# A change to a kernel

A Trainium2 kernel in Tile. Each change is traced through the code before it is run; then its result is given, and at the end why.

## The inputs

From the reference program:

~~~python
D_MODEL = 1024
BATCH = 1
SEQ = 2048
DEPTH = 1
GLA_HEADS = 4
GLA_WIDTH = 512
GLA_DV = GLA_WIDTH // GLA_HEADS
GLA_DK = GLA_DV // 2
GLA_KEY = GLA_HEADS * GLA_DK
GATE_RANK = 16
GATE_NORMALIZER = 16.0
GLA_CHUNK = 64
SG_GROUPS = 4
SG_WIDTH = 512
SG_CH = SG_WIDTH // SG_GROUPS
SG_CHUNK = 128
MIX_WIDTH = GLA_WIDTH + SG_WIDTH
D_FF = -(-8 * D_MODEL // (3 * 256)) * 256
NORM_EPS = 1e-5
W_Q = GLA_KEY
W_K = GLA_KEY
W_V = GLA_WIDTH
W_GLR = GATE_RANK
W_GOUT = GLA_WIDTH
W_SU = SG_WIDTH
W_SV = SG_WIDTH
IN_COLS = W_Q + W_K + W_V + W_GLR + W_GOUT + W_SU + W_SV
SPLITS = (W_Q,
          W_Q + W_K,
          W_Q + W_K + W_V,
          W_Q + W_K + W_V + W_GLR,
          W_Q + W_K + W_V + W_GLR + W_GOUT,
          W_Q + W_K + W_V + W_GLR + W_GOUT + W_SU)
kernel_name = "gla_sgu_parallel_hybrid_block"
_first_inputs = setup_inputs
_narrow_inputs = setup_inputs
~~~

The reference program's inputs, by name, type and shape:

~~~text
x: float32 [1, 2048, 1024]
norm1_w: float32 [1, 1024]
w_in: float32 [1, 1024, 2576]
w_gate_up: float32 [1, 16, 256]
b_gate_up: float32 [1, 256]
gla_norm_w: float32 [1, 128]
sg_ln_w: float32 [1, 4, 128]
sg_ln_b: float32 [1, 4, 128]
sg_w_s: float32 [1, 4, 128, 128]
sg_b_s: float32 [1, 4, 128]
w_out: float32 [1, 1024, 1024]
norm2_w: float32 [1, 1024]
w_ffn_gate: float32 [1, 1024, 2816]
w_ffn_up: float32 [1, 1024, 2816]
w_ffn_down: float32 [1, 2816, 1024]
final_norm_w: float32 [1024]
~~~

## The kernel

This version passes the check below. Parts that the changes do not touch are left out, as marked.

~~~python
from contextlib import ExitStack
import concourse.bass as bass
import concourse.tile as tile
from concourse import mybir
from concourse.masks import make_identity
from concourse._compat import with_exitstack
F32 = mybir.dt.float32
F32R = mybir.dt.float32r
I32 = mybir.dt.int32
BF16 = mybir.dt.bfloat16
AF = mybir.ActivationFunctionType
ALU = mybir.AluOpType
P = 128
D = 1024
T = 2048
NB = 512
TT = NB // P
KD = D // P
HEADS = 4
DK = 64
DV = 128
RANK = 16
CH = 64
DFF = 2816
NF = DFF // P
EPS = 1e-5
C_V, C_GLR, C_GOUT, C_SU, C_SV = 512, 1024, 1040, 1552, 2064
@with_exitstack
def hybrid_block(ctx, tc, x, norm1_w, w_in, w_gate_up, b_gate_up, gla_norm_w, sg_ln_w, sg_ln_b,
                 sg_w_s, sg_b_s, w_out, norm2_w, w_ffn_gate, w_ffn_up, w_ffn_down, final_norm_w, out):
    nc = tc.nc
    x2, o2 = x[0], out[0]
    w_in, w_out, w_g, w_u, w_d = w_in[0], w_out[0], w_ffn_gate[0], w_ffn_up[0], w_ffn_down[0]
    const = ctx.enter_context(tc.tile_pool(name="const", bufs=1))
    big = ctx.enter_context(tc.tile_pool(name="big", bufs=16))
    rawp = ctx.enter_context(tc.tile_pool(name="rawp", bufs=3))
    wp = ctx.enter_context(tc.tile_pool(name="wp", bufs=8))
    nwp = ctx.enter_context(tc.tile_pool(name="nwp", bufs=2))
    tp = ctx.enter_context(tc.tile_pool(name="tp", bufs=7))
    sm = ctx.enter_context(tc.tile_pool(name="sm", bufs=4))
    psp = ctx.enter_context(tc.tile_pool(name="psp", bufs=8, space=bass.MemoryType.PSUM))
    dram = ctx.enter_context(tc.tile_pool(name="dram", bufs=1, space=bass.MemoryType.DRAM))
    def ps():
        return psp.tile([P, 512], F32, name="ps", tag="ps")
    def bigt(dt, name):
        return big.tile([P, 4, 512], dt, name=name, tag="big")
    def tpt(name, dt=F32):
        return tp.tile([P, 512], dt, name=name, tag="tp")
    def f32(ap):
        return ap.bitcast(F32)
    bg = []
    def tick():
        for g in list(bg):
            if next(g, bg) is bg:
                bg.remove(g)
    def finish(g):
        while g in bg:
            if next(g, bg) is bg:
                bg.remove(g)
    def start(g):
        bg.append(g)
        return g
    half = const.tile([P, 4], F32, name="half")
    nc.vector.memset(half, -0.5)
    ident = const.tile([P, P], F32, name="ident")
    make_identity(nc, ident)
    def norm_w(w):
        t = nwp.tile([P, D], F32, name="nw", tag="nw")
        nc.sync.dma_start(t, w.partition_broadcast(P))
        return t
    def split(hi, lo, src):
        nc.scalar.copy(hi, src)
        nc.vector.tensor_tensor(lo, src, f32(hi), ALU.subtract)
    def view(pool, dt, name, a, b):
        t = pool.tile([P, 1024], dt, name=name, tag="slot")
        return t[:, :a * b].rearrange("p (a b) -> p a b", b=b)
    def load_w(srcs, a, b):
        raw = view(rawp, F32, "raw", a, b)
        o = 0
        for s in srcs:
            nc.sync.dma_start(raw[:, :, o:o + s.shape[2]], s)
            o += s.shape[2]
        hi, lo = view(wp, F32R, "whi", a, b), view(wp, F32R, "wlo", a, b)
        split(hi, lo, raw)
        return hi, lo
    def mm3(o, l, r, first, last):
        (lh, ll), (rh, rl) = l, r
        nc.tensor.matmul(o, lhsT=ll, rhs=rh, start=first, stop=False)
        nc.tensor.matmul(o, lhsT=lh, rhs=rl, start=False, stop=False)
        nc.tensor.matmul(o, lhsT=lh, rhs=rh, start=False, stop=last)
    def rsq(dst, ss, n, k):
        nc.vector.tensor_scalar(dst, ss, 1.0 / n, EPS, ALU.mult, ALU.add)
        nc.gpsimd.tensor_tensor(dst, dst, half[:, :k], ALU.pow)
    def row_rstd(src):
        junk = tp.tile([P, D], BF16, name="junk", tag="tp")
        st = sm.tile([P, 2], F32, name="st")
        nc.scalar.activation(junk, src, AF.Square, accum_out=st[:, 0:1])
        rsq(st[:, 1:2], st[:, 0:1], D, 1)
        return st[:, 1:2]
    class Act:
        def __init__(self, nk, name):
            self.nk = nk
            n = (nk + 3) // 4
            self.hi = [bigt(F32R, f"{name}h{i}") for i in range(n)]
            self.lo = [bigt(F32R, f"{name}l{i}") for i in range(n)]
        def __call__(self, k, a=0, b=NB):
            return self.hi[k // 4][:, k % 4, a:b], self.lo[k // 4][:, k % 4, a:b]
        def row(self, k, n=1):
            s = slice(k % 4, k % 4 + n)
            return self.hi[k // 4][:, s, :], self.lo[k // 4][:, s, :]
        def put(self, i, t, src):
            s = slice(t * P, (t + 1) * P)
            split(self.hi[i][:, :, s], self.lo[i][:, :, s], src.rearrange("p (a b) -> p a b", b=P))
    def row_tiles(u):
        return [u[t // 2].rearrange("p a b -> p (a b)")[:, (t % 2) * D:(t % 2 + 1) * D] for t in range(TT)]
    def norm_prep(src, w, xs=None):
        if xs is None:
            xs = rawp.tile([P, D], F32, name="xs", tag="slot")
        nc.vector.scalar_tensor_tensor(xs, src, row_rstd(src), w, ALU.mult, ALU.mult)
        return xs
    def norm_put(put, t, xs):
        for i in range(2):
            pt = ps()
            for k in range(4):
                nc.tensor.transpose(pt[:, k * P:(k + 1) * P], xs[:, (4 * i + k) * P:(4 * i + k + 1) * P], ident)
            put(i, t, pt)
    def dma_x(src, blk, ts=range(TT), hx=None):
        hx = hx or row_tiles([bigt(F32, f"hx{i}") for i in range(2)])
        for t in ts:
            r = blk * NB + t * P
            nc.sync.dma_start(hx[t], src[r:r + P, :])
        return hx
    def norm_rows(hx, put, w, xs=None):
        u = bigt(F32, "xsu").rearrange("p (c a) b -> p c (a b)", c=2)
        if xs is None:
            yield
            xs = norm_prep(hx[0], w, u[:, 0])
        for t in range(TT):
            nxt = norm_prep(hx[t + 1], w, u[:, (t + 1) % 2]) if t + 1 < TT else None
            yield
            norm_put(put, t, xs)
            xs = nxt
    def tok_load(w, col_list, k0, kk):
        return load_w([w[k0 * P:(k0 + kk) * P, c0:c0 + c].rearrange("(k p) c -> p k c", p=P) for c0, c in col_list], kk,
                      sum(c for _, c in col_list))
    def tok_group(w, col_list, act, ks=2, order=None, outer=False, done=None, before=None, ws=None, hook=None, pre=None):
        n = sum(c for _, c in col_list)
        order = order or list(range(0, act.nk, ks))
        acc = [None] * TT
        def load(k0):
            return tok_load(w, col_list, k0, min(ks, act.nk - k0))
        def products(t, k0, hi, lo):
            if acc[t] is None:
                acc[t] = ps()
            for j in range(hi.shape[1]):
                mm3(acc[t][:, :n], act(k0 + j, t * P, (t + 1) * P), (hi[:, j, :], lo[:, j, :]),
                    k0 == order[0] and j == 0, k0 == order[-1] and j == hi.shape[1] - 1)
        if outer:
            ws = ws or [load(k0) for k0 in order]
            for t in range(TT):
                for k0, (hi, lo) in zip(order, ws):
                    if hook:
                        hook(t, k0)
                    products(t, k0, hi, lo)
                done(t, acc[t])
                tick()
        else:
            for k0 in order:
                if before and k0 in before:
                    finish(before[k0])
                hi, lo = pre.pop(k0) if pre and k0 in pre else load(k0)
                for t in range(TT):
                    products(t, k0, hi, lo)
                    if k0 == order[-1]:
                        done(t, acc[t])
                tick()
    def col_load(w, c0):
        return [load_w([w[k0 * P:(k0 + 4) * P, c0:c0 + 2 * P].rearrange("(k p) c -> p k c", p=P)], 4, 2 * P) for k0 in (0, 4)]
    def col_pair(ws, act, a=0, b=NB):
        acc = [ps(), ps()]
        for i, (hi, lo) in enumerate(ws):
            for k in range(4):
                for c in range(2):
                    cs = slice(c * P, (c + 1) * P)
                    mm3(acc[c][:, :b - a], (hi[:, k, cs], lo[:, k, cs]), act(4 * i + k, a, b), i + k == 0, i == 1 and k == 3)
            tick()
        return acc
    hx = dma_x(x2, 0, [0])
    n1w = norm_w(norm1_w[0])
    xs0 = norm_prep(hx[0], n1w)
    first_cols = [(C_SV, 256), (C_GLR, RANK)]
    first_w = [tok_load(w_in, first_cols, k0, min(3, KD - k0)) for k0 in range(0, KD, 3)]
    dma_x(x2, 0, range(1, TT), hx)
    nT = Act(KD, "nT")
    g_n1 = norm_rows(hx, nT.put, n1w, xs0)
    next(g_n1)
    next(g_n1)
    start(g_n1)
    gnw = const.tile([P, DV], F32, name="gnw")
    nc.sync.dma_start(gnw, gla_norm_w[0].partition_broadcast(P))
    carry = const.tile([P, NB // CH, CH], F32, name="carry")
    nc.vector.memset(carry, 1.0)
    nc.vector.memset(carry[:, :, 0:1], 0.0)
    ones = tpt("ones")[:, :P]
    nc.vector.memset(ones, 1.0)
    keep = const.tile([P, P], F32, name="keep")
    nc.gpsimd.affine_select(keep, ones, [[1, P]], ALU.is_ge, 0.0, base=0, channel_multiplier=-1)
    nc.vector.memset(keep[0:CH, CH:P], 0.0)
    keep_i = keep.bitcast(I32)
    hd = dram.tile([T, D], F32, name="hd")
    ad = [dram.tile([7, NF // 2, P, NB], F32, name=f"ad{i}") for i in range(2)]
    td = dram.tile([4, NF // 2, P, 512], F32, name="td")
    bd = dram.tile([2, P, 4, NB], F32, name="bd")
    LR = 96
    wup = const.tile([LR, 2 * P], F32R, name="wup")
    glr = const.tile([P, TT, LR], F32, name="glr")
    nc.gpsimd.memset(glr, 0.0)
    wsT = const.tile([P, 4, P], F32, name="wsT")
    sgb = const.tile([P, 4, P], F32, name="sgb")
    cols = const.tile([P, 6], F32, name="cols")
    bgc, lnwc = cols[:, 0:2], cols[:, 2:6]
    def constants():
        wraw = tpt("wupraw")
        nc.gpsimd.memset(wraw[:LR, :2 * P], 0.0)
        for r in range(3):
            nc.sync.dma_start(wraw[32 * r:32 * r + RANK, :2 * P], w_gate_up[0])
        nc.scalar.copy(wup, wraw[:LR, :2 * P])
        nc.vector.tensor_tensor(wup[64:LR], wraw[64:LR, :2 * P], f32(wup[64:LR]), ALU.subtract)
        vecs = tpt("vecs")[:6, :P]
        nc.sync.dma_start(vecs[0:2], b_gate_up.rearrange("o (t p) -> (o t) p", p=P))
        nc.sync.dma_start(vecs[2:6], sg_ln_w[0])
        lnb_bc = tp.tile([P, 4, P], F32, name="lnb_bc", tag="tp")
        bs_bc = tp.tile([1, 4, P], F32, name="bs_bc", tag="tp")
        nc.sync.dma_start(lnb_bc, sg_ln_b[0].partition_broadcast(P))
        nc.sync.dma_start(bs_bc, sg_b_s[0].unsqueeze(0))
        raws = []
        for i in range(2):
            wraw = tpt("wraw").rearrange("p (a b) -> p a b", b=P)
            for j in range(2):
                nc.sync.dma_start(wraw[:, 2 * j], sg_w_s[0, 2 * i + j])
                nc.gpsimd.affine_select(wraw[:, 2 * j + 1], wraw[:, 2 * j], [[-1, P]], ALU.is_ge, 0.0, base=0, channel_multiplier=1)
                raws.append(wraw[:, 2 * j + 1])
        yield
        pv = ps()
        nc.tensor.transpose(pv[:, :6], vecs, ident[:6, :6])
        nc.vector.tensor_copy(cols, pv[:, :6])
        pw = ps()
        for g in range(4):
            nc.tensor.transpose(pw[:, g * P:(g + 1) * P], raws[g], ident)
        nc.vector.tensor_copy(wsT, pw.rearrange("p (a b) -> p a b", b=P))
        yield
        pb = ps()
        for g in range(4):
            o = pb[:, g * P:(g + 1) * P]
            nc.tensor.matmul(o, lhsT=lnb_bc[:, g, :], rhs=wsT[:, g, :], start=True, stop=False)
            nc.tensor.matmul(o, lhsT=ones[0:1, :], rhs=bs_bc[:, g, :], start=False, stop=True)
        nc.vector.tensor_copy(sgb, pb.rearrange("p (a b) -> p a b", b=P))
    def down_sums():
        for j in range(NF // 2):
            raw, t = bigt(F32, "wdraw"), bigt(F32, "wdt")
            for c in range(2):
                nc.sync.dma_start(raw[:, 2 * c:2 * c + 2].rearrange("p l d -> p (l d)"), w_d[(2 * j + c) * P:(2 * j + c + 1) * P, :])
            b11, b12, b21, b22 = (raw[:, i] for i in range(4))
            nc.vector.tensor_tensor(t[:, 0], b12, b11, ALU.subtract)
            nc.vector.tensor_tensor(t[:, 1], b22, t[:, 0], ALU.subtract)
            nc.vector.tensor_tensor(t[:, 2], b22, b12, ALU.subtract)
            nc.vector.tensor_tensor(t[:, 3], b21, t[:, 1], ALU.subtract)
            nc.sync.dma_start(td[:, j].rearrange("m p d -> p m d"), t)
            for _ in range(4):
                yield
    start(constants())
    start(down_sums())
    def mix(blk, nT, first_w, s0, s1):
        sv = bigt(F32, "sv")
        glrT = tp.tile([LR, NB], F32R, name="glrT", tag="tp")
        def first_done(t, acc):
            g = glr[:, t]
            hi = sm.tile([P, RANK], F32R, name="glrhi")
            nc.scalar.copy(hi, acc[:, 256:256 + RANK])
            nc.vector.tensor_copy(g[:, 0:RANK], f32(hi))
            nc.vector.tensor_copy(g[:, 64:64 + RANK], f32(hi))
            nc.vector.tensor_tensor(g[:, 32:32 + RANK], acc[:, 256:256 + RANK], f32(hi), ALU.subtract)
            nc.scalar.activation(sv[:, t, 0:256], acc[:, 0:256], AF.Gelu)
            start(glr_put(t, g))
        def glr_put(t, g):
            yield
            pg = ps()
            nc.tensor.transpose(pg[:LR, :P], g, ident)
            nc.vector.tensor_copy(glrT[:, t * P:(t + 1) * P], pg[:LR, :P])
        tok_group(w_in, first_cols, nT, ks=3, outer=blk == 0, done=first_done, ws=first_w)
        eu = bigt(F32, "eu")
        eu2 = bigt(F32, "eu2")
        eb, ei, ee = eu[:, 0:2], eu[:, 2:4], eu2[:, 0:2]
        kend = eu2[:, 2:4].rearrange("p a (c b) -> p (a c) b", b=2 * P).rearrange("p t (a b) -> p t a b", b=P)
        dec = sm.tile([P, 2, NB // CH], F32, name="dec", bufs=2)
        def decay():
            yield
            pks = [ps(), ps()]
            for p in range(2):
                nc.tensor.matmul(pks[p], lhsT=wup[:, p * P:(p + 1) * P], rhs=glrT, start=True, stop=True)
            for p in range(2):
                pk = pks[p]
# ... lines 303 to 307 left out
                nc.scalar.activation(ab, ab, AF.Ln, bias=1.0)
                nc.vector.tensor_tensor(la, la, ab, ALU.subtract)
                nc.vector.tensor_tensor_scan(bc, carry.rearrange("p c t -> p (c t)"), la, 0.0, ALU.mult, ALU.add)
                bc3 = bc.rearrange("p (c t) -> p c t", t=CH)
                nc.vector.tensor_tensor(la.rearrange("p (c t) -> p c t", t=CH), bc3[:, :, CH - 1:CH].to_broadcast([P, NB // CH, CH]), bc3, ALU.subtract)
                nc.scalar.activation(eb[:, p, :], bc, AF.Exp, scale=1.0 / 16.0)
                nc.scalar.activation(ei[:, p, :], bc, AF.Exp, scale=-1.0 / 16.0)
                nc.scalar.activation(ee[:, p, :], la, AF.Exp, scale=1.0 / 16.0)
                nc.vector.tensor_copy(dec[:, p, :], eb[:, p, :].rearrange("p (c t) -> p c t", t=CH)[:, :, CH - 1])
        g_dec = start(decay())
        ak = col_pair(col_load(w_in, 256), nT)
        finish(g_dec)
        for p in range(2):
            nc.vector.tensor_tensor(ei[:, p, :], ak[p], ei[:, p, :], ALU.mult)
            nc.vector.tensor_tensor(ee[:, p, :], ak[p], ee[:, p, :], ALU.mult)
        aq = col_pair(col_load(w_in, 0), nT)
        for p in range(2):
            nc.vector.scalar_tensor_tensor(eb[:, p, :], aq[p], DK ** -0.5, eb[:, p, :], ALU.mult, ALU.mult)
        qd, kinv = eb, ei
        v = bigt(F32, "v")
        def kend_put():
            yield
            for t in range(TT):
                pt = ps()
                for p in range(2):
                    nc.tensor.transpose(pt[:, p * P:(p + 1) * P], ee[:, p, t * P:(t + 1) * P], ident)
                nc.vector.tensor_copy(kend[:, t], pt[:, :2 * P].rearrange("p (a b) -> p a b", b=P))
                yield
        g_kend = start(kend_put())
        tok_group(w_in, [(C_V, 512)], nT, done=lambda t, acc: nc.scalar.copy(v[:, t, :], acc))
        finish(g_kend)
        stu = bigt(F32, "stu").rearrange("p a (b c) -> p (a b) c", c=2 * DV)
        states = [s0] + [stu[:, i].rearrange("p (a b) -> p a b", b=DV) for i in range(2 * TT - 1)] + [s1]
        scu = bigt(F32, "scu")
        scs = [scu[:, t].rearrange("p (h a b) -> p h a b", a=2, b=P) for t in range(TT)]
        nc.gpsimd.memset(scu, 0.0)
        def chunks():
            for t in range(TT):
                pu = [ps(), ps()]
                for c in range(2):
                    rows = slice(c * CH, (c + 1) * CH)
                    for h in range(HEADS):
                        p, hh = h // 2, h % 2
                        nc.tensor.matmul(pu[c][hh * DK:(hh + 1) * DK, p * DV:(p + 1) * DV],
                                         lhsT=kend[rows, t, p, hh * DK:(hh + 1) * DK],
                                         rhs=v[rows, t, h * DV:(h + 1) * DV], start=True, stop=True)
                for c in range(2):
                    state, new = states[2 * t + c:2 * t + c + 2]
                    for p in range(2):
                        nc.vector.scalar_tensor_tensor(new[:, p, :], state[:, p, :], dec[:, p, 2 * t + c:2 * t + c + 1],
                                                       pu[c][:, p * DV:(p + 1) * DV], ALU.mult, ALU.add)
                pq = [ps(), ps()]
                for p in range(2):
                    for hh in range(2):
                        nc.tensor.matmul(pq[hh][:, p * P:(p + 1) * P],
                                         lhsT=kinv[hh * DK:(hh + 1) * DK, p, t * P:(t + 1) * P],
                                         rhs=qd[hh * DK:(hh + 1) * DK, p, t * P:(t + 1) * P], start=True, stop=True)
                for hh in range(2):
                    nc.vector.copy_predicated(scs[t][:, hh], keep_i.unsqueeze(1).to_broadcast([P, 2, P]),
                                              pq[hh][:, :2 * P].rearrange("p (a b) -> p a b", b=P))
                yield
        g_chunks = start(chunks())
        tok_group(w_in, [(C_SV + 256, 256)], nT, ks=4,
                  done=lambda t, acc: nc.scalar.activation(sv[:, t, 256:512], acc[:, :256], AF.Gelu))
        def sv_norm():
            for t in range(TT):
                st = sm.tile([P, 4, 6], F32, name="bst")
                mv = sm.tile([P, 4, 2], F32, name="mv")
                rs = sm.tile([P, 4], F32, name="rs")
# ... lines 377 to 380 left out
                for g in range(4):
                    sl = sv[:, t, g * P:(g + 1) * P]
                    nc.vector.tensor_scalar(sl, sl, mv[:, g, 0:1], rs[:, g:g + 1], ALU.subtract, ALU.mult)
                yield
        g_svn = start(sv_norm())
        gw = bigt(F32, "gw")
        def gate_done(t, acc):
            nc.scalar.activation(gw[:, t, :], acc, AF.Silu)
            g3 = gw[:, t, :].rearrange("p (h e) -> p h e", e=DV)
            nc.vector.tensor_tensor(g3, g3, gnw.unsqueeze(1).to_broadcast([P, HEADS, DV]), ALU.mult)
        tok_group(w_in, [(C_GOUT, 512)], nT, done=gate_done)
        finish(g_chunks)
        finish(g_svn)
        mixT = Act(KD, "mixT")
        def attend():
            oms = []
            for t in range(TT + 2):
                if t >= 2:
                    pt = ps()
                    for h in range(HEADS):
                        nc.tensor.transpose(pt[:, h * P:(h + 1) * P], oms[t - 2][:, h * DV:(h + 1) * DV], ident)
                    mixT.put(0, t - 2, pt)
                if t >= TT:
                    yield
                    continue
                ss = sm.tile([P, HEADS], F32, name="ss")
                om, sq = tpt("om"), tpt("sq")
                oms.append(om)
                pos = [ps(), ps()]
                for p in range(2):
                    o = [pos[hh][:, p * DV:(p + 1) * DV] for hh in range(2)]
                    for hh in range(2):
                        h = 2 * p + hh
                        nc.tensor.matmul(o[hh], lhsT=scs[t][:, hh, p, :], rhs=v[:, t, h * DV:(h + 1) * DV], start=True, stop=False)
                    for c in range(2):
                        for hh in range(2):
                            nc.tensor.matmul(o[hh][c * CH:(c + 1) * CH],
                                             lhsT=qd[hh * DK:(hh + 1) * DK, p, t * P + c * CH:t * P + (c + 1) * CH],
                                             rhs=states[2 * t + c][hh * DK:(hh + 1) * DK, p, :], start=False, stop=True)
                for h in range(HEADS):
                    p, hh = h // 2, h % 2
                    nc.scalar.activation(sq[:, :DV], pos[hh][:, p * DV:(p + 1) * DV], AF.Square, accum_out=ss[:, h:h + 1])
                rsq(ss, ss, DV, HEADS)
                for h in range(HEADS):
                    p, hh = h // 2, h % 2
                    nc.vector.scalar_tensor_tensor(om[:, h * DV:(h + 1) * DV], pos[hh][:, p * DV:(p + 1) * DV], ss[:, h:h + 1],
                                                   gw[:, t, h * DV:(h + 1) * DV], ALU.mult, ALU.mult)
                yield
        g_att = start(attend())
        def gate_pair(i, acc):
            sus = []
            for c in range(2):
# ... lines 433 to 451 left out
        return mixT, g_att, pre
    def residual(hx, dh, acc, t):
        sl = hx[t][:, dh * 512:(dh + 1) * 512]
        nc.vector.tensor_tensor(sl, acc, sl, ALU.add)
    def project(blk, hx, mixT, g_att, pre, put, outer, ahead=None):
        def norm2_put(t, xs):
            yield
            if t == TT - 1:
                yield
            norm_put(put, t, xs)
        def out_done(t, acc):
            residual(hx, 1, acc, t)
            r = blk * NB + t * P
            nc.sync.dma_start(hd[r:r + P, :], hx[t])
            if outer:
                gens.append(start(norm2_put(t, norm_prep(hx[t], n2w))))
        def hook(t, k0):
            if t == TT - 1 and k0 == 0:
                ahead(2)
            if t == TT - 1 and k0 == KD - 2:
                finish(gens[t - 1])
        gens = []
        n2w = norm_w(norm2_w[0])
        tok_group(w_out, [(0, 512)], mixT, order=[4, 6, 0, 2], before={0: g_att}, pre=pre, done=lambda t, acc: residual(hx, 0, acc, t))
        tok_group(w_out, [(512, 512)], mixT, outer=outer, done=out_done, hook=hook)
        if not outer:
            start(norm_rows(hx, put, n2w))
        return gens
    ORDER = (1, 2, 5, 7, 6, 3, 4)
    AHEAD = 6
    class Weights:
        def __init__(self, w, c0, act, put, tmp, unit=False):
            srcs = [w[k0 * P:(k0 + 4) * P, c0:c0 + 2 * P].rearrange("(k p) c -> p k c", p=P) for k0 in (0, 4)]
            if unit:
                u = bigt(F32, "raw2").rearrange("p a (b c) -> p (a b) c", c=2 * P)
                raws = [u[:, 0:4], u[:, 4:8]]
            else:
                raws = [view(rawp, F32, "raw", 4, 2 * P) for _ in range(2)]
            for r, x in zip(raws, srcs):
# ... lines 491 to 493 left out
        def prep(self, m):
            a = self.a
            def comb(x, y, op, dst=None):
                dst = tpt("sw").rearrange("p (a b) -> p a b", b=P) if dst is None else dst
                nc.vector.tensor_tensor(dst, x, y, op)
                return dst
# ... lines 500 to 509 left out
            o = wp.tile([P, 2, 4, P], F32R, name="op", tag="slot")
            split(o[:, 0], o[:, 1], src)
            self.op[m] = o[:, 0], o[:, 1]
        def mul(self, m):
# ... lines 514 to 532 left out
            elif m == 4:
                nc.vector.tensor_tensor(t[7], t[7], o, ALU.add)
                self.put(1, 0, t[7], t[1], t[7])
    def gate_up(s, act):
        def matrices(i):
            unit = []
            def part(k):
                if not unit:
                    unit.append(bigt(F32, "cg"))
                return unit[0][:, k]
            def put_gate(c, l, x, y, tmp):
                g = part(2 * c + l)
                nc.vector.tensor_tensor(g, x, y, ALU.add)
                nc.scalar.activation(g, g, AF.Silu)
            def put_up(c, l, x, y, tmp):
                g = part(2 * c + l)
                u = tpt("u") if tmp is None else tmp
                nc.vector.tensor_tensor(u, x, y, ALU.add)
                nc.vector.tensor_tensor(g, u, g, ALU.mult)
                at = {(0, 0): 1, (1, 0): 2, (1, 1): 4}
                if (c, l) in at:
                    nc.sync.dma_start(ad[s][at[c, l] - 1, i], g)
                if (c, l) == (1, 0):
                    cs = bigt(F32, "cs")
                    a11, a21, a12, a22 = (part(k) for k in range(4))
                    nc.vector.tensor_tensor(cs[:, 0], a21, a22, ALU.add)
                    nc.vector.tensor_tensor(cs[:, 1], cs[:, 0], a11, ALU.subtract)
                    nc.vector.tensor_tensor(cs[:, 2], a11, a21, ALU.subtract)
                    nc.vector.tensor_tensor(cs[:, 3], a12, cs[:, 1], ALU.subtract)
                    nc.sync.dma_start(ad[s][4:7, i].rearrange("m p t -> p m t"), cs[:, 0:3])
                    nc.sync.dma_start(ad[s][2, i], cs[:, 3])
            def tmp_gate(m):
                return tpt("p1") if m == 1 else part({5: 1, 7: 2, 0: 3}[m])
            def tmp_up(m):
                return tpt(f"p{m}")
            return [lambda: Weights(w_g, 2 * i * P, act, put_gate, tmp_gate),
                    lambda: Weights(w_u, 2 * i * P, act, put_up, tmp_up, i == 0)]
        seq = []
        for i in range(NF // 2):
            mats = matrices(i)
            if i == 0:
                seq += [(2 * i + j, mats[j], m) for m in ORDER for j in range(2)]
            else:
                seq += [(2 * i + j, mats[j], m) for j in range(2) for m in ORDER]
        made, preps = {}, iter(seq)
        todo = [0]
        def ahead(n):
            while todo[0] < min(n, len(seq)):
                key, make, m = next(preps)
                if key not in made:
                    made[key] = make()
                made[key].prep(m)
                todo[0] += 1
        def run(late):
            for at, (key, _, m) in enumerate(seq):
                ahead(at + AHEAD + 1)
                if at == len(seq) - 5:
                    start(late)
                made[key].mul(m)
                tick()
        return ahead, run
    def down(s):
        wd = w_d.rearrange("(j c p) (l d) -> c l p j d", c=2, p=P, d=512)
        right = {1: wd[0, 0], 2: wd[1, 0], 3: wd[1, 1]}
        right.update({m: td[i].rearrange("j p d -> p j d") for i, m in enumerate((5, 6, 7, 4))})
        order = (1, 2, 6, 5, 7, 3, 4)
        grans = [(m, j, min(2, NF // 2 - j)) for m in order for j in range(0, NF // 2, 2)]
        loaded = []
        hx = []
        def unit_parts(name, k):
            a = bigt(F32R, name).rearrange("p (x a) b -> p x a b", x=2)
            return a[:, 0, :k], a[:, 1, :k]
        def load(spare=False):
            m, j, k = grans.pop(0)
            raw = view(rawp, F32, "raw", k, NB)
            nc.sync.dma_start(raw, ad[s][m - 1, j:j + k].rearrange("j p t -> p j t"))
            a = unit_parts("aop", k)
            split(*a, raw)
            if spare:
                raw = view(rawp, F32, "raw", k, NB)
                nc.sync.dma_start(raw, right[m][:, j:j + k])
                b = unit_parts("bop", k)
                split(*b, raw)
            else:
                b = load_w([right[m][:, j:j + k]], k, 512)
            loaded.append((a, b))
        def begin():
            load()
            yield
            load()
        def load_h():
            for i in range(2):
                us = [bigt(F32, f"hx{k}") for k in range(2)]
                hx.extend(row_tiles(us))
            for i in range(2):
                for t in range(TT):
                    dma_x(hd, 2 * s + i, [t], hx[i * TT:(i + 1) * TT])
                    yield
        def run(nxt):
# ... lines 632 to 634 left out
            def drain(m, t, o):
                h = {(i, l): hx[i * TT + t][:, l * 512:(l + 1) * 512] for i in range(2) for l in range(2)}
                ut = u[:, t]
                def add(i, l, y):
                    nc.vector.tensor_tensor(h[i, l], h[i, l], y, ALU.add)
                def finish_row(i, first):
                    st = sm.tile([P, 4], F32, name="st2")
                    for l in (first, 1 - first):
                        junk = tpt("junk", BF16)
                        nc.scalar.activation(junk, h[i, l], AF.Square, accum_out=st[:, l:l + 1])
                    nc.vector.tensor_tensor(st[:, 2:3], st[:, 0:1], st[:, 1:2], ALU.add)
                    rsq(st[:, 3:4], st[:, 2:3], D, 1)
                    r = (2 * s + i) * NB + t * P
                    for l in range(2):
                        cs = slice(l * 512, (l + 1) * 512)
                        nc.vector.scalar_tensor_tensor(h[i, l], h[i, l], st[:, 3:4], fw[:, cs], ALU.mult, ALU.mult)
                        nc.sync.dma_start(o2[r:r + P, cs], h[i, l])
                if m == 1:
                    nc.scalar.copy(ut, o)
                    add(0, 0, ut)
                elif m == 2:
                    add(0, 0, o)
                elif m == 6:
                    nc.vector.tensor_tensor(ut, ut, o, ALU.add)
                elif m == 5:
                    x = tpt("x")
                    nc.vector.tensor_tensor(x, ut, o, ALU.add)
                    add(0, 1, x)
                    add(1, 1, x)
                elif m == 7:
                    add(1, 1, o)
                    nc.vector.tensor_tensor(ut, ut, o, ALU.add)
                    add(1, 0, ut)
                elif m == 3:
                    add(0, 1, o)
                    finish_row(0, 0)
                elif m == 4:
                    add(1, 0, o)
                    finish_row(1, 1)
            def products(o, t, j, a, b, k):
                ts = slice(t * P, (t + 1) * P)
                mm3(o, (a[0][:, k, ts], a[1][:, k, ts]), (b[0][:, k], b[1][:, k]), j + k == 0, j + k == NF // 2 - 1)
            steps = range(0, NF // 2, 2)
            for m in order:
                if m == order[-1] and nxt is None:
                    while grans:
                        load(len(loaded) >= 4)
                    for t in range(TT):
                        o = ps()
                        for j, (a, b) in zip(steps, loaded):
                            for k in range(a[0].shape[1]):
                                products(o, t, j, a, b, k)
                        drain(m, t, o)
                    break
                acc = [ps() for _ in range(TT)]
                for j in steps:
                    while len(loaded) < 3 and grans:
                        load()
                    a, b = loaded.pop(0)
                    for k in range(a[0].shape[1]):
                        for t in range(TT):
                            products(acc[t], t, j, a, b, k)
                    tick()
                if m == order[-2] and nxt:
                    nxt()
                for t in range(TT):
                    drain(m, t, acc[t])
        return begin, run
    cs = [const.tile([P, 2, DV], F32, name=f"cs{i}") for i in range(2)]
    nc.vector.memset(cs[0], 0.0)
    for s in range(2):
        blk = 2 * s
        mixT, g_att, pre = mix(blk, nT, first_w, cs[0], cs[1])
        first_w = None
        hx1 = dma_x(x2, blk + 1)
        nT = Act(KD, "nT")
        g_n1 = start(norm_rows(hx1, nT.put, norm_w(norm1_w[0])))
        b1 = [None, None]
        def put_first(i, t, pt):
            if b1[i] is None:
                b1[i] = bigt(F32, f"b1{i}")
            nc.scalar.copy(b1[i][:, :, t * P:(t + 1) * P], pt.rearrange("p (a b) -> p a b", b=P))
            if t == TT - 1:
                nc.sync.dma_start(bd[i], b1[i])
        project(blk, hx, mixT, g_att, pre, put_first, False)
        finish(g_n1)
        blk += 1
        mixT, g_att, pre = mix(blk, nT, None, cs[1], cs[0])
        hx = hx1
        b1 = [bigt(F32, f"b1{i}") for i in range(2)]
        b2 = [None, None]
        tm = {}
        def operand(m, src):
            tm[m] = bigt(F32R, f"t{m}h"), bigt(F32R, f"t{m}l")
            split(*tm[m], src)
        def put_second(i, t, pt):
            ts = slice(t * P, (t + 1) * P)
            if b2[i] is None:
                b2[i] = bigt(F32, f"b2{i}")
            nc.scalar.copy(b2[i][:, :, ts], pt.rearrange("p (a b) -> p a b", b=P))
            if i == 0:
                if 5 not in tm:
                    tm[5] = bigt(F32R, "t5h"), bigt(F32R, "t5l")
                d = tpt("t5").rearrange("p (a b) -> p a b", b=P)
                nc.vector.tensor_tensor(d, b2[0][:, :, ts], b1[0][:, :, ts], ALU.subtract)
                split(tm[5][0][:, :, ts], tm[5][1][:, :, ts], d)
            else:
                b12, b22, b11, b21 = (b[:, :, ts] for b in b2 + b1)
                nc.vector.tensor_tensor(b12, b22, b12, ALU.subtract)
                nc.vector.tensor_tensor(b11, b12, b11, ALU.add)
                nc.vector.tensor_tensor(b21, b21, b11, ALU.subtract)
        def first_operands():
            for i in range(2):
                nc.sync.dma_start(b1[i], bd[i])
            yield
            operand(1, b1[0])
            yield
            operand(2, b1[1])
        start(first_operands())
        ahead, run = gate_up(s, tm)
        gens = project(blk, hx, mixT, g_att, pre, put_second, True, ahead)
        def last_operands():
            for g in gens:
                while g in bg:
                    yield
            for m, b in ((7, b2[0]), (6, b1[0]), (3, b2[1]), (4, b1[1])):
                operand(m, b)
                yield
        start(last_operands())
        d_start, d_run = down(s)
        run(d_start())
        tm.clear()
        nxt = {}
        def prefetch():
            nxt["hx"] = dma_x(x2, 2 * s + 2)
            nxt["nT"] = Act(KD, "nT")
            nxt["g"] = start(norm_rows(nxt["hx"], nxt["nT"].put, norm_w(norm1_w[0])))
        d_run(prefetch if s == 0 else None)
        if s == 0:
            finish(nxt["g"])
            hx, nT = nxt["hx"], nxt["nT"]
_INS = ['x', 'norm1_w', 'w_in', 'w_gate_up', 'b_gate_up', 'gla_norm_w', 'sg_ln_w', 'sg_ln_b', 'sg_w_s', 'sg_b_s',
        'w_out', 'norm2_w', 'w_ffn_gate', 'w_ffn_up', 'w_ffn_down', 'final_norm_w']
_OUTS = [((1, 2048, 1024), 'float32')]
def kernel(**inputs):
# ... lines 780 to 785 left out
    arrays, args = {}, []
    for name in _INS:
        a = _np.ascontiguousarray(inputs[name])
        arrays[f"in_{name}_dram"] = a
        args.append(nc.dram_tensor(f"in_{name}_dram", a.shape, _mybir.dt.from_np(a.dtype), kind="ExternalInput").ap())
    for i, (shape, dtype) in enumerate(_OUTS):
        dt = _mybir.dt.from_np(_np.dtype(dtype))
        args.append(nc.dram_tensor(f"out_{i}_dram", shape, dt, kind="ExternalOutput").ap())
# ... lines 794 to 799 left out
~~~

## The check

Each version is built for the chip and then run in the instruction-level simulator with its race detector on. The run must end, and the outputs must be finite and agree with the reference within bounds. A version can fail by a data race, a semaphore race, a deadlock, NaN or inf, wrong values, a read of memory that it has not written, or a refusal by the build. The simulator fills memory that was never written with NaN and refuses most reads of bytes that still belong to an earlier tile. Tile gives a tile its slot at its first write; tiles of one tag take their slots in the order in which the code first writes them, while other ready work may be reordered; a deadlock over slots is found when the kernel is built.

## Change 1, to the kernel above

~~~diff
--- before.py
+++ after.py
@@ -130,11 +130,11 @@
             r = blk * NB + t * P
             nc.sync.dma_start(hx[t], src[r:r + P, :])
         return hx
-    def norm_rows(hx, put, w, xs=None):
+    def norm_rows(hx, put, w, wait=1):
         u = bigt(F32, "xsu").rearrange("p (c a) b -> p c (a b)", c=2)
-        if xs is None:
-            yield
-            xs = norm_prep(hx[0], w, u[:, 0])
+        for _ in range(wait):
+            yield
+        xs = norm_prep(hx[0], w, u[:, 0])
         for t in range(TT):
             nxt = norm_prep(hx[t + 1], w, u[:, (t + 1) % 2]) if t + 1 < TT else None
             yield
@@ -143,7 +143,7 @@
     def tok_load(w, col_list, k0, kk):
         return load_w([w[k0 * P:(k0 + kk) * P, c0:c0 + c].rearrange("(k p) c -> p k c", p=P) for c0, c in col_list], kk,
                       sum(c for _, c in col_list))
-    def tok_group(w, col_list, act, ks=2, order=None, outer=False, done=None, before=None, ws=None, hook=None, pre=None):
+    def tok_group(w, col_list, act, ks=2, order=None, outer=None, done=None, before=None, ws=None, hook=None, pre=None):
         n = sum(c for _, c in col_list)
         order = order or list(range(0, act.nk, ks))
         acc = [None] * TT
@@ -157,12 +157,14 @@
                     k0 == order[0] and j == 0, k0 == order[-1] and j == hi.shape[1] - 1)
         if outer:
             ws = ws or [load(k0) for k0 in order]
-            for t in range(TT):
+            for ts in outer:
                 for k0, (hi, lo) in zip(order, ws):
                     if hook:
-                        hook(t, k0)
-                    products(t, k0, hi, lo)
-                done(t, acc[t])
+                        hook(ts[-1], k0)
+                    for t in ts:
+                        products(t, k0, hi, lo)
+                for t in ts:
+                    done(t, acc[t])
                 tick()
         else:
             for k0 in order:
@@ -187,14 +189,14 @@
         return acc
     hx = dma_x(x2, 0, [0])
     n1w = norm_w(norm1_w[0])
-    xs0 = norm_prep(hx[0], n1w)
+    dma_x(x2, 0, [1], hx)
     first_cols = [(C_SV, 256), (C_GLR, RANK)]
-    first_w = [tok_load(w_in, first_cols, k0, min(3, KD - k0)) for k0 in range(0, KD, 3)]
-    dma_x(x2, 0, range(1, TT), hx)
     nT = Act(KD, "nT")
-    g_n1 = norm_rows(hx, nT.put, n1w, xs0)
+    g_n1 = norm_rows(hx, nT.put, n1w, 0)
     next(g_n1)
     next(g_n1)
+    first_w = [tok_load(w_in, first_cols, k0, min(3, KD - k0)) for k0 in range(0, KD, 3)]
+    dma_x(x2, 0, range(2, TT), hx)
     start(g_n1)
     gnw = const.tile([P, DV], F32, name="gnw")
     nc.sync.dma_start(gnw, gla_norm_w[0].partition_broadcast(P))
@@ -203,9 +205,10 @@
     nc.vector.memset(carry[:, :, 0:1], 0.0)
     ones = tpt("ones")[:, :P]
     nc.vector.memset(ones, 1.0)
-    keep = const.tile([P, P], F32, name="keep")
-    nc.gpsimd.affine_select(keep, ones, [[1, P]], ALU.is_ge, 0.0, base=0, channel_multiplier=-1)
-    nc.vector.memset(keep[0:CH, CH:P], 0.0)
+    keep = const.tile([P, CH], F32, name="keep")
+    for c in range(2):
+        rows = slice(c * CH, (c + 1) * CH)
+        nc.gpsimd.affine_select(keep[rows], ones[rows, :CH], [[1, CH]], ALU.is_ge, 0.0, base=0, channel_multiplier=-1)
     keep_i = keep.bitcast(I32)
     hd = dram.tile([T, D], F32, name="hd")
     ad = [dram.tile([7, NF // 2, P, NB], F32, name=f"ad{i}") for i in range(2)]
@@ -256,6 +259,8 @@
             nc.tensor.matmul(o, lhsT=ones[0:1, :], rhs=bs_bc[:, g, :], start=False, stop=True)
         nc.vector.tensor_copy(sgb, pb.rearrange("p (a b) -> p a b", b=P))
     def down_sums():
+        for _ in range(8):
+            yield
         for j in range(NF // 2):
             raw, t = bigt(F32, "wdraw"), bigt(F32, "wdt")
             for c in range(2):
@@ -270,7 +275,7 @@
                 yield
     start(constants())
     start(down_sums())
-    def mix(blk, nT, first_w, s0, s1):
+    def mix(blk, nT, first_w):
         sv = bigt(F32, "sv")
         glrT = tp.tile([LR, NB], F32R, name="glrT", tag="tp")
         def first_done(t, acc):
@@ -287,7 +292,7 @@
             pg = ps()
             nc.tensor.transpose(pg[:LR, :P], g, ident)
             nc.vector.tensor_copy(glrT[:, t * P:(t + 1) * P], pg[:LR, :P])
-        tok_group(w_in, first_cols, nT, ks=3, outer=blk == 0, done=first_done, ws=first_w)
+        tok_group(w_in, first_cols, nT, ks=3, outer=((0,), (1,), (2,), (3,)) if blk == 0 else None, done=first_done, ws=first_w)
         eu = bigt(F32, "eu")
         eu2 = bigt(F32, "eu2")
         eb, ei, ee = eu[:, 0:2], eu[:, 2:4], eu2[:, 0:2]
@@ -320,10 +325,22 @@
         for p in range(2):
             nc.vector.tensor_tensor(ei[:, p, :], ak[p], ei[:, p, :], ALU.mult)
             nc.vector.tensor_tensor(ee[:, p, :], ak[p], ee[:, p, :], ALU.mult)
+        left = bigt(F32, "left").rearrange("p (a b) c -> p a b c", b=2)
+        rights = [bigt(F32, f"right{i}").rearrange("p t (a b d) -> p t b a d", b=2, d=DV) for i in range(2)]
+        def right(n):
+            return rights[n % 2][:, n // 2]
+        def mine(hh):
+            return slice(hh * DK, (hh + 1) * DK)
+        def other(hh):
+            return mine(1 - hh)
+        for hh in range(2):
+            nc.gpsimd.memset(left[other(hh), hh], 0.0)
         aq = col_pair(col_load(w_in, 0), nT)
         for p in range(2):
-            nc.vector.scalar_tensor_tensor(eb[:, p, :], aq[p], DK ** -0.5, eb[:, p, :], ALU.mult, ALU.mult)
-        qd, kinv = eb, ei
+            for hh in range(2):
+                rows = mine(hh)
+                nc.vector.scalar_tensor_tensor(left[rows, hh, p], aq[p][rows], DK ** -0.5, eb[rows, p, :], ALU.mult, ALU.mult)
+        kinv = ei
         v = bigt(F32, "v")
         def kend_put():
             yield
@@ -335,12 +352,11 @@
                 yield
         g_kend = start(kend_put())
         tok_group(w_in, [(C_V, 512)], nT, done=lambda t, acc: nc.scalar.copy(v[:, t, :], acc))
+        for c in range(2):
+            for hh in range(2):
+                src = v[c * CH:(c + 1) * CH].rearrange("q t (a b d) -> q (t a) b d", b=2, d=DV)[:, :, hh]
+                nc.sync.dma_start(rights[c][other(hh)].rearrange("q t b a d -> q (t a) b d")[:, :, hh], src)
         finish(g_kend)
-        stu = bigt(F32, "stu").rearrange("p a (b c) -> p (a b) c", c=2 * DV)
-        states = [s0] + [stu[:, i].rearrange("p (a b) -> p a b", b=DV) for i in range(2 * TT - 1)] + [s1]
-        scu = bigt(F32, "scu")
-        scs = [scu[:, t].rearrange("p (h a b) -> p h a b", a=2, b=P) for t in range(TT)]
-        nc.gpsimd.memset(scu, 0.0)
         def chunks():
             for t in range(TT):
                 pu = [ps(), ps()]
@@ -352,20 +368,28 @@
                                          lhsT=kend[rows, t, p, hh * DK:(hh + 1) * DK],
                                          rhs=v[rows, t, h * DV:(h + 1) * DV], start=True, stop=True)
                 for c in range(2):
-                    state, new = states[2 * t + c:2 * t + c + 2]
+                    n = 2 * t + c
                     for p in range(2):
-                        nc.vector.scalar_tensor_tensor(new[:, p, :], state[:, p, :], dec[:, p, 2 * t + c:2 * t + c + 1],
-                                                       pu[c][:, p * DV:(p + 1) * DV], ALU.mult, ALU.add)
+                        for hh in range(2):
+                            rows = mine(hh)
+                            new = right(n + 1)[rows, hh, p] if n + 1 < NB // CH else state[rows, p]
+                            nc.vector.scalar_tensor_tensor(new, right(n)[rows, hh, p], dec[rows, p, n:n + 1],
+                                                           pu[c][rows, p * DV:(p + 1) * DV], ALU.mult, ALU.add)
                 pq = [ps(), ps()]
                 for p in range(2):
-                    for hh in range(2):
-                        nc.tensor.matmul(pq[hh][:, p * P:(p + 1) * P],
-                                         lhsT=kinv[hh * DK:(hh + 1) * DK, p, t * P:(t + 1) * P],
-                                         rhs=qd[hh * DK:(hh + 1) * DK, p, t * P:(t + 1) * P], start=True, stop=True)
+                    for c in range(2):
+                        ts = slice((2 * t + c) * CH, (2 * t + c + 1) * CH)
+                        for hh in range(2):
+                            nc.tensor.matmul(pq[hh][other(hh), (2 * p + c) * CH:(2 * p + c + 1) * CH],
+                                             lhsT=kinv[mine(hh), p, ts], rhs=left[mine(hh), hh, p, ts], start=True, stop=True)
                 for hh in range(2):
-                    nc.vector.copy_predicated(scs[t][:, hh], keep_i.unsqueeze(1).to_broadcast([P, 2, P]),
-                                              pq[hh][:, :2 * P].rearrange("p (a b) -> p a b", b=P))
+                    rows = other(hh)
+                    nc.vector.copy_predicated(left[rows, hh, :, t * P:(t + 1) * P].rearrange("q p (c i) -> q p c i", i=CH),
+                                              keep_i[rows].unsqueeze(1).unsqueeze(1).to_broadcast([CH, 2, 2, CH]),
+                                              pq[hh][rows, :4 * CH].rearrange("q (p c i) -> q p c i", c=2, i=CH))
                 yield
+        for hh in range(2):
+            nc.scalar.copy(right(0)[mine(hh), hh], state[mine(hh)])
         g_chunks = start(chunks())
         tok_group(w_in, [(C_SV + 256, 256)], nT, ks=4,
                   done=lambda t, acc: nc.scalar.activation(sv[:, t, 256:512], acc[:, :256], AF.Gelu))
@@ -408,15 +432,11 @@
                 oms.append(om)
                 pos = [ps(), ps()]
                 for p in range(2):
-                    o = [pos[hh][:, p * DV:(p + 1) * DV] for hh in range(2)]
                     for hh in range(2):
-                        h = 2 * p + hh
-                        nc.tensor.matmul(o[hh], lhsT=scs[t][:, hh, p, :], rhs=v[:, t, h * DV:(h + 1) * DV], start=True, stop=False)
-                    for c in range(2):
-                        for hh in range(2):
-                            nc.tensor.matmul(o[hh][c * CH:(c + 1) * CH],
-                                             lhsT=qd[hh * DK:(hh + 1) * DK, p, t * P + c * CH:t * P + (c + 1) * CH],
-                                             rhs=states[2 * t + c][hh * DK:(hh + 1) * DK, p, :], start=False, stop=True)
+                        for c in range(2):
+                            n = 2 * t + c
+                            nc.tensor.matmul(pos[hh][c * CH:(c + 1) * CH, p * DV:(p + 1) * DV],
+                                             lhsT=left[:, hh, p, n * CH:(n + 1) * CH], rhs=right(n)[:, hh, p], start=True, stop=True)
                 for h in range(HEADS):
                     p, hh = h // 2, h % 2
                     nc.scalar.activation(sq[:, :DV], pos[hh][:, p * DV:(p + 1) * DV], AF.Square, accum_out=ss[:, h:h + 1])
@@ -472,7 +492,7 @@
                 finish(gens[t - 1])
         gens = []
         n2w = norm_w(norm2_w[0])
-        tok_group(w_out, [(0, 512)], mixT, order=[4, 6, 0, 2], before={0: g_att}, pre=pre, done=lambda t, acc: residual(hx, 0, acc, t))
+        tok_group(w_out, [(0, 512)], mixT, order=[4, 0, 6, 2], before={0: g_att}, pre=pre, done=lambda t, acc: residual(hx, 0, acc, t))
         tok_group(w_out, [(512, 512)], mixT, outer=outer, done=out_done, hook=hook)
         if not outer:
             start(norm_rows(hx, put, n2w))
@@ -677,38 +697,42 @@
             steps = range(0, NF // 2, 2)
             for m in order:
                 if m == order[-1] and nxt is None:
-                    while grans:
-                        load(len(loaded) >= 4)
-                    for t in range(TT):
-                        o = ps()
+                    for ts in ((0, 1), (2,), (3,)):
+                        acc = {t: ps() for t in ts}
                         for j, (a, b) in zip(steps, loaded):
                             for k in range(a[0].shape[1]):
-                                products(o, t, j, a, b, k)
-                        drain(m, t, o)
+                                for t in ts:
+                                    products(acc[t], t, j, a, b, k)
+                        for t in ts:
+                            drain(m, t, acc[t])
                     break
                 acc = [ps() for _ in range(TT)]
                 for j in steps:
-                    while len(loaded) < 3 and grans:
-                        load()
+                    while len(loaded) < (5 if m == order[-2] and nxt is None else 3) and grans:
+                        load(len(loaded) >= 3)
                     a, b = loaded.pop(0)
                     for k in range(a[0].shape[1]):
                         for t in range(TT):
                             products(acc[t], t, j, a, b, k)
                     tick()
-                if m == order[-2] and nxt:
-                    nxt()
+                if m == order[-2]:
+                    if nxt:
+                        nxt()
+                    else:
+                        while grans:
+                            load(len(loaded) >= 4)
                 for t in range(TT):
                     drain(m, t, acc[t])
         return begin, run
-    cs = [const.tile([P, 2, DV], F32, name=f"cs{i}") for i in range(2)]
-    nc.vector.memset(cs[0], 0.0)
+    state = const.tile([P, 2, DV], F32, name="state")
+    nc.vector.memset(state, 0.0)
     for s in range(2):
         blk = 2 * s
-        mixT, g_att, pre = mix(blk, nT, first_w, cs[0], cs[1])
+        mixT, g_att, pre = mix(blk, nT, first_w)
         first_w = None
         hx1 = dma_x(x2, blk + 1)
         nT = Act(KD, "nT")
-        g_n1 = start(norm_rows(hx1, nT.put, norm_w(norm1_w[0])))
+        g_n1 = start(norm_rows(hx1, nT.put, norm_w(norm1_w[0]), 2))
         b1 = [None, None]
         def put_first(i, t, pt):
             if b1[i] is None:
@@ -716,17 +740,18 @@
             nc.scalar.copy(b1[i][:, :, t * P:(t + 1) * P], pt.rearrange("p (a b) -> p a b", b=P))
             if t == TT - 1:
                 nc.sync.dma_start(bd[i], b1[i])
-        project(blk, hx, mixT, g_att, pre, put_first, False)
+        project(blk, hx, mixT, g_att, pre, put_first, None)
         finish(g_n1)
         blk += 1
-        mixT, g_att, pre = mix(blk, nT, None, cs[1], cs[0])
+        mixT, g_att, pre = mix(blk, nT, None)
         hx = hx1
         b1 = [bigt(F32, f"b1{i}") for i in range(2)]
         b2 = [None, None]
         tm = {}
         def operand(m, src):
             tm[m] = bigt(F32R, f"t{m}h"), bigt(F32R, f"t{m}l")
-            split(*tm[m], src)
+            for k in range(4):
+                split(tm[m][0][:, k], tm[m][1][:, k], src[:, k])
         def put_second(i, t, pt):
             ts = slice(t * P, (t + 1) * P)
             if b2[i] is None:
@@ -738,26 +763,29 @@
                 d = tpt("t5").rearrange("p (a b) -> p a b", b=P)
                 nc.vector.tensor_tensor(d, b2[0][:, :, ts], b1[0][:, :, ts], ALU.subtract)
                 split(tm[5][0][:, :, ts], tm[5][1][:, :, ts], d)
-            else:
-                b12, b22, b11, b21 = (b[:, :, ts] for b in b2 + b1)
-                nc.vector.tensor_tensor(b12, b22, b12, ALU.subtract)
-                nc.vector.tensor_tensor(b11, b12, b11, ALU.add)
-                nc.vector.tensor_tensor(b21, b21, b11, ALU.subtract)
+        def sums():
+            b12, b22, b11, b21 = b2 + b1
+            return (b12, b22, b12, ALU.subtract), (b11, b12, b11, ALU.add), (b21, b21, b11, ALU.subtract)
         def first_operands():
             for i in range(2):
                 nc.sync.dma_start(b1[i], bd[i])
             yield
+            yield
             operand(1, b1[0])
             yield
             operand(2, b1[1])
         start(first_operands())
         ahead, run = gate_up(s, tm)
-        gens = project(blk, hx, mixT, g_att, pre, put_second, True, ahead)
+        gens = project(blk, hx, mixT, g_att, pre, put_second, ((0, 1), (2,), (3,)), ahead)
         def last_operands():
             for g in gens:
                 while g in bg:
                     yield
-            for m, b in ((7, b2[0]), (6, b1[0]), (3, b2[1]), (4, b1[1])):
+            s7, s6, s4 = sums()
+            for m, b, args in ((7, b2[0], s7), (6, b1[0], s6), (3, b2[1], None), (4, b1[1], s4)):
+                if args:
+                    for k in range(4):
+                        nc.vector.tensor_tensor(*(b[:, k] for b in args[:3]), args[3])
                 operand(m, b)
                 yield
         start(last_operands())
~~~

### Trace

**Step 1. The diff, in order.**
- `norm_rows`: `xs` gives way to `wait`, the number of leading yields; tag `big`.
- `tok_group`: `outer` becomes a tuple of row groups; up to two `ps` accumulators at once.
- Start: DMA of row tile 1 moves earlier; `next(g_n1)` twice now precedes `first_w` and `dma_x(x2, 0, range(2, TT), hx)`.
- `keep` becomes [128, 64], two `affine_select` calls.
- `down_sums` waits 8 ticks.
- `mix`: `left`, `rights` (tag `big`) replace `stu`, `scu`; v is moved by DMA; the state is `state`.
- `chunks` and `attend`: new operand layout, one matmul with K=128 per chunk.
- `project`: order [4, 0, 6, 2].
- `down.run`: deeper prefetch and last row groups (0,1),(2,),(3,).
- Main loop: `wait=2`, sums of whole tiles, `operand` in four parts.

**Step 2. Startup rows.** Which rows of `hx` exist when the generator is advanced? `hx = dma_x(x2, 0, [0])` writes `hx[0]`, and `dma_x(x2, 0, [1], hx)` writes `hx[1]`. `row_tiles` puts tiles 0 and 1 in unit 0 and tiles 2 and 3 in unit 1. So unit 1 has no writer yet.

`norm_rows(hx, nT.put, n1w, 0)` has zero leading yields. The first `next` runs `xs = norm_prep(hx[0], ...)`, then t=0: `nxt = norm_prep(hx[t + 1], ...)` reads `hx[1]`, then yields. Both rows have been loaded.

The second `next` resumes after that yield: `norm_put(put, 0, xs)`, `xs = nxt`, then t=1: `nxt = norm_prep(hx[2], w, u[:, 0])`, and only then the yield. `norm_prep` emits `nc.scalar.activation(junk, src, AF.Square, ...)` and a `scalar_tensor_tensor`, both reading `hx[2]`.

`dma_x(x2, 0, range(2, TT), hx)` stands after both `next` calls and after `first_w`. Could Tile order the DMA before the read? It derives dependencies from the order in which code is traced, so the later DMA is a write after a read, held behind it.

In the old text the DMA of `range(1, TT)` came before both calls. There too the second `next` reached `hx[2]`, but after its load. The new text reads unit 1 of `hx` with no earlier write, and that unit does not even have a slot, since a slot comes with the first write. This is certain on every schedule.

**Step 3. Is row 3 affected too?** `hx[3]` is first read at the third advance, from `tick()` inside `mix`, after the DMA. Only row 2 is read early.

**Step 4. Mask.** `keep[rows]` has 64 partitions and is filled with i − partition ≥ 0, base 0. For c=1 this needs the channel counted from the operand's start. The Trainium skill does not say how this instruction counts it, so this remains a lesser doubt. Both halves are written before `copy_predicated` reads them.

**Step 5. Layout of `left` and `right`.** For h = 2p + hh, `right(n)[:, hh, p]` is column block h of `rights[n % 2][:, n // 2]`. For n=0, 3, 7 that gives rights[0] row 0, rights[1] row 1, rights[1] row 3. The v DMA sends rows c·64.. of tile t to `other(hh)` of `rights[c][:, t]`, which is chunk 2t+c. State goes to `mine(hh)`; `right(0)` comes from `state` by `nc.scalar.copy`, and the last update n=7 writes `state[rows, p]`. In `left`, `mine(hh)` holds scaled q, while `other(hh)` is a zero memset and then predicated scores. Every one of the 128 contracted partitions has a writer, and the sum is q·state plus scores·v.

**Step 6. PSUM.** `pq[hh]` receives only row tile `mine(hh)` and column half `other(hh)`; `pos[hh]` receives full-K matmuls at column halves c. Every matmul there is a group by itself with `start=True, stop=True`, so the bit clearing that the Trainium skill describes under "PSUM — Partial Sum Buffer" loses no partial sum. The predicated copy has three free dims [2, 2, 64], and its SBUF mask and destination start at the same partition.

**Step 7. `big` slots in `mix`.** Before `gw`: nT 4, hx 2, sv, eu, eu2, left, two rights, v = 13; `gw` makes 14, and one `down_sums` pair makes 16. After `chunks`, eu, eu2 and v have no further printed use: 11, plus `mixT` 4 = 15. This fits, as far as the printed part of `gate_pair` shows.

**Step 8. Second projection.** With (0,1),(2,),(3,), `xs` for rows 0, 1 and 2 are live together: three `rawp` slots of three. The tick after row 2 puts rows 0 and 1. Then `ahead(2)` may take two raws beside xs2, and `finish(gens[2])` frees xs2 before row 3's. It closes at exactly three.

**Step 9. Last `down` product.** During m=3 the five loaded entries turn into spare ones: at its end four m=4 entries hold 8 units. The two further loads are spare, giving 12, plus four `hx` units = 16. `ut` is last used at m=7. That equals `bufs=16`, though u's allocation is left out.

**Step 10. Order and sums.** `before={0: g_att}` still finishes `attend` before k0=0. `sums()` gives b12 = b22 − b12, b11 = b12 + b11, b21 = b21 − b11; the yields run s7, s6, s4 in that dependency order, and b2[1] is not altered. The values agree with the old ones.

**Step 11. Weighing.** The early read of `hx[2]` in Step 2 is certain and comes among the first instructions of the kernel. The mask in Step 4 is only a possibility and is met later. The forecast is a refused read of never-written memory; should the read get through instead, it would appear as NaN.

Verdict before the run: it reads memory that it has not written, or goes out of bounds (chance of passing: 4 in 100).

### Result

The version read memory that it had not written, or went out of bounds.

~~~text
RuntimeError: Attempt to read data for sbuf tensor hx1_89 (id: 9) accessed memory that's uninitialized
~~~

## Trying a fix

Step 2 already found this fault: `hx1_89` in the message is unit 1 of `hx`, read as `hx[2]` by the second `next(g_n1)` before any load. A repair must load row 2 first; moving only that row keeps both advances ahead of `first_w`.

~~~diff
--- before.py
+++ after.py
@@ -190,5 +190,5 @@
     hx = dma_x(x2, 0, [0])
     n1w = norm_w(norm1_w[0])
-    dma_x(x2, 0, [1], hx)
+    dma_x(x2, 0, [1, 2], hx)
     first_cols = [(C_SV, 256), (C_GLR, RANK)]
     nT = Act(KD, "nT")
@@ -197,5 +197,5 @@
     next(g_n1)
     first_w = [tok_load(w_in, first_cols, k0, min(3, KD - k0)) for k0 in range(0, KD, 3)]
-    dma_x(x2, 0, range(2, TT), hx)
+    dma_x(x2, 0, range(3, TT), hx)
     start(g_n1)
     gnw = const.tile([P, DV], F32, name="gnw")
~~~

Row 2 now has a traced write before its norm, and row 3 is loaded before the first tick inside `mix` reads it. The patch adds no tile. The risk lies in what the early stop hid: the channel count of the `affine_select` on the upper half. The printed code supports it, though omitted lines leave some doubt. Chance of passing: 82 in 100.

The patched version passed the check.

The run confirms the cause, and the patch cures the fault. The run does not test the patch on a chip. The try said that the printed code supports the channel count of `affine_select`; the code needs that count to begin at the operand's start but does not show that it does, so only the run bears it out. Both hunks belong to one move, so neither was tested alone. Row 2's load now comes ahead of the weight loads of `first_w`; both the kernel before the change and change 1 had it behind them. Placing the second `next(g_n1)` below change 1's load of rows 2 and 3 would also put that load first.

## Why change 1 failed

The rule comes from the code: a generator's reads are traced where it is advanced, and dependencies follow traced order, so a row's load must be traced before the `next` that reads it. Before the change, `dma_x(x2, 0, range(1, TT), hx)` stood ahead of both calls. Not run on a chip, but the code settles harm there: row tile 2 of block 0 would be normalised from whatever bytes its slot held before the load.

The trace in hindsight. Steps 2 and 3 decide the case, and both hold in naming row 2 alone as read early. Step 2's remark that the unit "does not even have a slot" is not confirmed: the message reports a read of a placed tensor with id 9.

The doubt left in Step 4, how `affine_select` counts channels for the upper 64 partitions, is settled for the simulator, since the patched version keeps those lines and its values agree.

Step 7's second sum leaves out the `down_sums` pair that its first sum counts: 15 and 2 make 17 against 16, so that sum alone does not show a fit. A later tile can wait until such a pair is released, and the patched version builds without a deadlock. Steps 8 and 9 reached three `rawp` slots and 16 `big` units; the patched version keeps these too. Steps 7 and 9 leaned in part on left-out lines.

To carry over. When loads and the calls that advance a generator change places, list for each call every row that it reads, rows prepared ahead included, and check that the DMA of each is traced before the call.
